# A change to a kernel

A Trainium2 kernel in raw Bass. Each change is traced through the code before it is run; then its result is given, and at the end why.

## The inputs

From the reference program:

~~~python
D_MODEL = 1024
BATCH = 1
SEQ = 1024
DEPTH = 1
DEC_BATCH = 8
DEC_SEQ = 4
PAST_LEN = 4096
PAGE_SIZE = 128
C_CONV = D_MODEL
CONV_WIDTH = 31
N_HEADS = 8
QK_NOPE = 128
QK_ROPE = 64
V_DIM = 128
Q_LORA = 384
KV_LORA = 256
ROPE_THETA = 10000.0
Q_BLOCK = 128
ATTN_SCALE = (QK_NOPE + QK_ROPE) ** -0.5
D_FF = 2816
FFN_CONV_WIDTH = 3
DN_ALPHA = (2.0 * DEPTH) ** 0.25
DN_BETA = (8.0 * DEPTH) ** -0.25
LN_EPS = 1e-5
RMS_EPS = 1e-6
SPLIT_Q = 2 * C_CONV
SPLIT_KV = SPLIT_Q + Q_LORA
SPLIT_KR = SPLIT_KV + KV_LORA
SPLIT_GATE = SPLIT_KR + QK_ROPE
IN_WIDTH = SPLIT_GATE + 2 * D_MODEL
POOL_NUM, POOL_DEN = 5, 4
kernel_name = 'hybrid_conformer_mla_convffn_deepnorm_step'
~~~

The reference program's inputs, by name, type and shape:

~~~text
x_prompt: float32 [1, 1024, 1024]
x_sample: float32 [8, 4, 1024]
cache_kv_latent: float32 [1, 320, 128, 256]
cache_k_rope: float32 [1, 320, 128, 64]
state_conv: float32 [1, 8, 30, 1024]
state_ffn_conv: float32 [1, 8, 2, 5632]
page_table: int32 [8, 32]
w_in: float32 [1, 1024, 4800]
b_in: float32 [1, 4800]
conv_dw_w: float32 [1, 31, 1024]
conv_dw_b: float32 [1, 1024]
conv_ln_g: float32 [1, 1024]
conv_ln_b: float32 [1, 1024]
w_conv_out: float32 [1, 1024, 1024]
q_norm_g: float32 [1, 384]
w_uq: float32 [1, 384, 1536]
kv_norm_g: float32 [1, 256]
w_uk: float32 [1, 256, 8, 128]
w_uv: float32 [1, 256, 8, 128]
w_mla_out: float32 [1, 1024, 1024]
w_mix_out: float32 [1, 1024, 1024]
ln1_g: float32 [1, 1024]
ln1_b: float32 [1, 1024]
w_up: float32 [1, 1024, 5632]
ffn_dw_w: float32 [1, 3, 5632]
ffn_dw_b: float32 [1, 5632]
w_down: float32 [1, 2816, 1024]
ln2_g: float32 [1, 1024]
ln2_b: float32 [1, 1024]
~~~

## The kernel

This version passes the check below. Parts that the changes do not touch are left out, as marked.

~~~python
from contextlib import ExitStack
import numpy as np
import concourse.bass as bass
from concourse import mybir
F32 = mybir.dt.float32
F32R = mybir.dt.float32r
BF16 = mybir.dt.bfloat16
I32 = mybir.dt.int32
ALU = mybir.AluOpType
ACT = mybir.ActivationFunctionType
AX = mybir.AxisListType
P = 128
D = 1024
S = 1024
NB, NT = 8, 4
NS = NB * NT
T = S + NS
CW = 31
FW = 3
H = 8
DN, DR, DV = 128, 64, 128
QL, KL = 384, 256
# ... lines 23 to 25 left out
SCALE = (DN + DR) ** -0.5
# ... lines 27 to 30 left out
C_KR = C_KV + KL
C_G = C_KR + DR
NEG = -1.0e30
MT = D // P
CH = T // 3
# ... lines 36 to 39 left out
V_A, V_GL, V_Q, V_KV, V_KR = 0, 8, 16, 19, 21
V_GA, V_GB, V_CB, V_LG, V_LB, V_QG, V_KG, V_FB = 22, 30, 38, 46, 54, 62, 65, 67
# ... lines 42 to 44 left out
def program(nc, A, O):
    ctx = ExitStack()
    with ctx:
        base0 = (nc.sbuf_base + 63) // 64 * 64
        top = nc.sbuf_usable_end
        def at(name, shape, dt, off):
            size = int(np.prod(shape[1:])) * (2 if dt == BF16 else 4)
            assert base0 + off + size <= top, (name, base0 + off + size, top)
            return nc.alloc_sbuf_tensor_at(name, shape, dt, offset=base0 + off)
        def sem(name):
            return ctx.enter_context(nc.semaphore(name))
        ident = at("ident", [P, P], F32, 0)
# ... lines 57 to 64 left out
        RAW, HL = 2, 4
        R0 = 4480
# ... lines 67 to 72 left out
        N2 = N1C + MT
        N3 = N2 + 2 * H
        N4 = N3 + MT
        N5 = N4 + MT
        XB = MT * T * 4
# ... lines 78 to 92 left out
        Z = R1 + 4 * XB
# ... lines 94 to 109 left out
        ps6 = ctx.enter_context(nc.psum_tensor("ps6", [P, 6, 512], F32))
        psx = [ps6[:, 0:3, :], ps6[:, 3:6, :]]
        pst = ctx.enter_context(nc.psum_tensor("pst", [P, 2, 512], F32))
        def acc(j):
            return psx[j % 2][:, :, 0:CH]
        def dram(name, shape):
            return nc.dram_tensor(name, shape, F32, kind="Internal").ap()
# ... lines 117 to 119 left out
        z_d = dram("z_d", [6, P, T])
        ma_d = dram("ma_d", [MT, P, T])
        xb_d = dram("xb_d", [1, T])
        wm_d = dram("wm_d", [D, D])
# ... lines 124 to 129 stand in the diff
        qnl = at("qnl", [P, 3, T], F32R, X0 + 3 * 4224)
        gab = [at(f"gab{j}", [P, T], F32, X0 + 25344 + j * 4224) for j in range(2)]
        sqb = at("sqb", [P, 5, T], F32, X0 + 33792)
        ckvh = at("ckvh", [P, 2, T], F32R, X0 + 33792)
# ... lines 134 to 141 left out
        U0 = X0 + 2 * XB
# ... lines 143 to 149 left out
        vt = at("vt", [P, H, T], F32, U0)
# ... lines 151 to 159 left out
        cnr = at("cnr", [NS, KL], F32, Z + 27136)
        mnew = at("mnew", [H * NT, NB, NS], F32, Z + 28160)
        cnT = at("cnT", [P, 2, NS], F32, Z + 29184)
        krT = at("krT", [P, NS], F32, Z + 29440)
# ... lines 164 to 167 left out
        rs = at("rs", [P, 8], F32, Z + 29824)
# ... lines 169 to 179 stand in the diff
        orw = at("orw", [P, NB, KL], F32, A0 + 24576)
        px = at("px", [P, 8, P], F32, A0 + 40960)
        qlr = at("qlr", [P, 2, KL], F32, A0 + 40960)
# ... lines 183 to 194 stand in the diff
        efb = at("efb", [NB, 4, HT], F32, A0 + 51520)
        tfb = at("tfb", [NB, 4, HT], F32, A0 + 52032)
        lfb = at("lfb", [NB, HT], F32, A0 + 52544)
        rfb = at("rfb", [NB, HT], F32, A0 + 52672)
        ffb = at("ffb", [NB, 4, HT], F32, A0 + 52800)
        qall = at("qall", [P, 3, NB, HT], F32, A0 + 55552)
        pn = at("pn", [NS, HT], F32, Z + 31904)
# ... lines 202 to 208 stand in the diff
        FK = NB * (FW - 1)
# ... lines 210 to 306 left out
        w_used = sem("weight_products_done")
# ... lines 308 to 336 left out
        qr_t = sem("q_rope_terms")
        qr_lo = sem("q_rope_lo_done")
# ... lines 339 to 346 left out
        o_read = sem("pv_read")
        va_done = sem("first_values_in_psum")
        v_lo = sem("value_lo_done")
        smp_in = sem("sample_tables_in")
# ... lines 351 to 357 stand in the diff
        ql_p = sem("q_latent_done")
        ql_c = sem("q_latent_read")
# ... lines 360 to 369 stand in the diff
        or_done = sem("sample_out_copied")
        cm_p = sem("combine_steps_tensor")
        cm_v = sem("combine_steps_vector")
# ... lines 373 to 467 left out
        PVB = (0, 1, 1, 0)
# ... lines 469 to 488 left out
        T_ADD0, T_HI0, T_LO0 = (max(x.values()) for x in (VS, AS, GS))
        RR_IN0, F_IN0 = 16 * MT, [48, 32, 32, 32] + 4 * [8 * MT]
# ... lines 491 to 497 stand in the diff
        BN = {str(t): n for t, n in ((0, 2), (1, 4), (8, 6), (2, 8), (3, 10), (4, 15), (5, 16), (6, 17), (7, 18))}
# ... lines 499 to 505 left out
        d_bank = ((ps6[:, 2, :], ps6[:, 3, :], ps6[:, 0, :], ps6[:, 1, :]),
                  (pst[:, 0, :], pst[:, 1, :], ps6[:, 4, :], ps6[:, 5, :]))
        d_tile = lambda e, t: d_bank[e % 2][t]
# ... lines 509 to 518 stand in the diff
                    ).rearrange("p (h b t) -> p b h t", h=H, b=NB)
        def query_set(x):
            return (qrl[x // (LB // 2)][:, :, x % (LB // 2), :] if x < LB else qrr[:, :, x - LB, :]
                    ).rearrange("p b (h t) -> p b h t", h=H)
# ... lines 523 to 534 left out
        def _(sp):
# ... lines 536 to 538 left out
            for t in range(9):
# ... lines 540 to 549 left out
                if t == 0:
                    sp.dma_start(ident[:, :], A["c_ident"]).then_inc(c_in, 16)
            row = lambda v: v.rearrange("l (r p) -> (l r) p", p=P)
            rows = [(0, row(A["b_in"][:, 0:C_KR])), (V_GA, row(A["b_in"][:, C_G:])),
# ... lines 554 to 607 left out
            sp.wait_ge(w_used, N1C + HL)
# ... lines 609 to 616 left out
            with sp.Fori(1, MT // 2) as i:
                for t in range(2):
                    sp.wait_ge(lo_done, 2 * i + (N1C + t + 1))
                    sp.dma_start(slot3(wraw, (N1C + t) % RAW), w_co_v[:, :, bass.ds(i * (2 * P) + t * P, P)]
                                 ).then_inc(raw_in[(N1C + t) % RAW], 16)
            uq = A["w_uq"][0].rearrange("(k p) c -> p k c", p=P)
# ... lines 623 to 628 stand in the diff
                s0, s1_ = slot3(wraw, N2), wraw[:, (N2 + 1) % RAW, 0:4 * P].rearrange("p (k n) -> p k n", k=2)
                sp.dma_start(s0[:, 0:3, :], uq[:, :, h * HQ:h * HQ + DN]).then_inc(raw_in[0], 16)
                if s == 0:
                    for e in range(2):
                        sp.dma_start(s0[:, 3:6, e * DR:(e + 1) * DR], uq[:, :, (h + e) * HQ + DN:(h + e + 1) * HQ]
                                     ).then_inc(hq_in, 16)
                sp.dma_start(s0[:, 6:8, :], uk[:, :, h * DN:(h + 1) * DN]).then_inc(hq_in, 16)
                if s == 0:
# ... lines 637 to 644 stand in the diff
            w_dn_v = A["w_down"].rearrange("l (k p) c -> p (l k) c", p=P)
            def w_next(n):
                if n < N4:
                    load(n, w_mla_v[:, :, (n - N3) * P:(n - N3 + 1) * P])
# ... lines 649 to 657 left out
            for j in range(2):
# ... lines 659 to 664 stand in the diff
            for j in range(2):
# ... lines 666 to 838 left out
        def _(act):
            def hi(n):
                act.wait_ge(raw_in[n % RAW], 16 * (n // RAW + 1))
                act.wait_ge(w_used, n + 1)
                nc.scalar.activation(whi[:, n % HL, :], wraw[:, n % RAW, :], ACT.Copy).then_inc(hi_done, 1)
# ... lines 844 to 1085 left out
            def act_second_rope(h):
                act.wait_ge(proj_done, 2 * h + 1)
                for to, p0, n in ((0, DR, DR), (DR, DR + 32, 32), (DR + 32, DR, 32)):
                    ins = nc.scalar.activation(split(qrb[to:to + n, :]), psx[0][p0:p0 + n, :, 0:CH], ACT.Copy, scale=SCALE)
                ins.then_inc(free[0], 2)
            def act_values(h, i2, r):
# ... lines 1092 to 1094 left out
                else:
                    act.wait_ge(w_used, 2 * h + (N2 + HL + 2))
                nc.scalar.activation(vh[:, 2 * r:2 * r + 2, :, :].rearrange("p k e n -> p (k e n)"), psx[r % 2][:, 2, :], ACT.Copy
                                     ).then_inc(proj_hi, 1)
            def act_exp_row(h, i):
# ... lines 1100 to 1102 left out
                nc.scalar.activation(prob_block(i, pbuf[i % 3][:, 0:n]), score_block(i), ACT.Exp, bias=nmx[:, i:i + 1],
                                     accum_out=rs[:, i:i + 1]).then_inc(free[i % 2], 1)
# ... lines 1105 to 1109 left out
            def act_prob(h, q):
                for g in range(cum(q + 1) - cum(q)):
# ... lines 1112 to 1115 left out
                    nc.scalar.activation(pth[:, 4 * g:4 * g + nb, (q % 2) * P:(q % 2 + 1) * P],
                                         pst[:, bank, 0:nb * P].rearrange("p (k n) -> p k n", n=P), ACT.Copy
# ... lines 1118 to 1125 stand in the diff
                        act_prob(h, i - 2)
                    if i:
# ... lines 1128 to 1155 left out
                else:
# ... lines 1157 to 1159 left out
                    for r in range(4):
                        act.wait_ge(ql_t, r + 1)
                        nc.scalar.activation(wukT[:, 2 * r:2 * r + 2, :, :].rearrange("p h k n -> p (h k n)"),
# ... lines 1163 to 1168 stand in the diff
            act.wait_ge(orow_r, 10)
            for piece in ("query", "rope", "key"):
# ... lines 1171 to 1173 left out
                    act_head(2 * i + s, s, True, i)
            act_head(H - 2, 0, True, H // 2 - 1)
# ... lines 1176 to 1224 stand in the diff
            values_hi((MT - 1,), slice(EARLY, S))
            act.wait_ge(cm_p, 4)
            nc.scalar.activation(ol[:, 0, :, :].rearrange("p h (b t) -> p b h t", b=NB),
                                 pst[:, 0, 0:NB * HT].rearrange("p (b h t) -> p b h t", h=H, b=NB), ACT.Copy).then_inc(cm_a, 1)
# ... lines 1229 to 1234 left out
            nc.scalar.activation(vth[:, :, S:], vt[:, :, S:], ACT.Copy).then_inc(vh_done, 1)
# ... lines 1236 to 1241 left out
            def said(ins, sem_, name, table):
                told[name] = told.get(name, 0) + 1
                assert len(told) == table[name], name
                ins.then_inc(sem_, 1)
            def step(name, ins):
                said(ins, l1_s, name, AS)
            def square(m):
# ... lines 1249 to 1252 left out
                dst = tmp[m % 2] if m else stat
# ... lines 1254 to 1266 left out
            def biased(c, k, dst):
                return nc.scalar.activation(dst[:, k, part3(c)], res[:, k, part3(c)], ACT.Identity,
                                            bias=vec[:, V_L1B + k:V_L1B + k + 1])
# ... lines 1270 to 1302 left out
            def first_tap(q, v):
                f = q + v * FT
                tap, bias = fwv[:, f:f + 1], vec[:, V_FB + f:V_FB + f + 1]
# ... lines 1306 to 1490 left out
        def _(pool):
# ... lines 1492 to 1572 left out
            for h in range(H):
                for v, w in ((0, D), (1, 4 * P)):
# ... lines 1575 to 1578 left out
                    nc.gpsimd.tensor_tensor(wlo[:, n % HL, 0:w], wraw[:, v, 0:w],
                                            whi[:, n % HL, 0:w].bitcast(F32), ALU.subtract).then_inc(lo_done, 1 + h % 2)
            kv_rows = A["cache_kv_latent"].rearrange("l g (a r) c -> (l g a) (r c)", r=8)
            kr_rows = A["cache_k_rope"].rearrange("l g (a r) c -> (l g a) (r c)", r=8)
            def gather_rope(b, g):
                if b:
                    pool.wait_ge(ct_done, 5 * (b - 1) + 1)
# ... lines 1586 to 1617 stand in the diff
                lo(n)
# ... lines 1619 to 1625 left out
            def low(c):
                for k in (1, 3, 5, 7):
                    if k < 4:
# ... lines 1629 to 1631 left out
                        nc.gpsimd.tensor_scalar(res[:, k, part3(c)], res[:, k, part3(c)], vec[:, V_L1B + k:V_L1B + k + 1],
                                                None, ALU.add).then_inc(l1_g, 1)
# ... lines 1634 to 1636 left out
                    if c == 0 and k == 1:
                        pool.wait_ge(w_used, N5 + HL)
# ... lines 1639 to 1691 left out
        def _(dve):
# ... lines 1693 to 1896 left out
            def dve_values(h, r):
                dve.wait_ge(proj_hi, 5 * h + (4 + r))
                rows = slice(2 * r, 2 * r + 2)
# ... lines 1900 to 1948 left out
            dve.sem_inc(pt_lo, 2)
# ... lines 1950 to 1957 left out
            for g in range(4):
                nc.vector.tensor_scalar(idx[:, :, g], ptb[:, :], 16.0, part[:, g:g + 1],
                                        ALU.mult, ALU.add).then_inc(idx_done, 1)
# ... lines 1961 to 1963 left out
            hbt = lambda x: x.rearrange("p (h b t) -> p b h t", h=H, b=NB)
# ... lines 1965 to 2037 stand in the diff
            def values_lo(ks, cols=slice(0, S)):
# ... lines 2039 to 2043 left out
            dve.wait_ge(cm_p, 3)
            nc.vector.tensor_copy(olr[:, 1, :], psx[1][:, 1, 0:KL]).then_inc(cm_v, 1)
            dve.wait_ge(cm_p, 4)
            nc.vector.tensor_copy(ol[:, 1, :, :].rearrange("p h (b t) -> p b h t", b=NB),
                                  pst[:, 1, 0:NB * HT].rearrange("p (b h t) -> p b h t", h=H, b=NB)).then_inc(cm_v, 1)
            values_lo((1,))
            dve.wait_ge(vs_done, 1)
            nc.vector.tensor_copy(vsr[:, 1, :], psx[1][:, 1, 0:DV]).then_inc(cm_v, 1)
            values_lo((2, 3))
            dve.wait_ge(vh_done, 2 * MT + 1)
            nc.vector.tensor_tensor(vtl[:, :, S:], vt[:, :, S:], vth[:, :, S:].bitcast(F32), ALU.subtract).then_inc(vl_done, 1)
# ... lines 2055 to 2059 left out
            for m in range(MT):
                dve.wait_ge(w_used, N3 + m + HL + 1)
# ... lines 2062 to 2068 left out
                nc.vector.tensor_tensor(mt[m % 2][:, :], mt[m % 2][:, :], stg[m % 2][:, :], ALU.add).then_inc(mg_done, 1)
# ... lines 2070 to 2212 left out
            def a_sum(x):
# ... lines 2214 to 2219 left out
                elif e == 3:
                    dve.wait_ge(ml_done, F_LO0 + x - KH + 1)
                    ins = nc.vector.tensor_tensor(kept, kept, raw, ALU.subtract)
                else:
                    dve.wait_ge(l1_v, SUM0 + x - 3 * KH + 1)
                    ins = nc.vector.tensor_tensor(raw, raw, kept, ALU.subtract)
# ... lines 2226 to 2267 left out
            def add(name, out, a, b):
# ... lines 2269 to 2302 left out
                return halves_of(t)[h] if t < 8 else yrow[0:NS, h * NH:(h + 1) * NH]
# ... lines 2304 to 2310 stand in the diff
                    dve.wait_ge(p_add, PA[f"c2{h + 1}{t - TH}"])
# ... lines 2312 to 2318 left out
            def normalise(t):
# ... lines 2320 to 2325 left out
                for h in (1, 0):
                    ins = nc.vector.scalar_tensor_tensor(out=y_out_of(t, h), in0=y_part(t, h), scalar=mv[t][0:n, 0:1],
# ... lines 2328 to 2374 left out
        def _(pe):
# ... lines 2376 to 2692 left out
            pe.sem_inc(t_done, 3)
            pe.sem_inc(pv_done, 1)
# ... lines 2695 to 2707 left out
            pe.wait_ge(ql_r, 4)
            pe.wait_ge(free[0], U2[0] + 6 * H + 1)
            pe.wait_ge(free[1], U2[1] + 5 * H + 1)
            pe.wait_ge(o_read, 4 * H + 2)
            for half in range(2):
                for x in range(4):
                    h = 4 * half + x
# ... lines 2715 to 2790 stand in the diff
                    for w in (whi, wlo):
                        nc.tensor.matmul(psx[0][:, c, 0:CH], slot3(w, N3)[:, k, :], vth[:, k, part3(c)],
                                         start=k == 0 and w is whi, stop=False)
            def mla_lo(cs_, ks):
                for k in ks:
                    pe.wait_ge(vl_done, max(MT // 2 + 1 if 2 in cs_ else 0, k + (1 if k < MT // 2 else 2)))
                    for c in cs_:
# ... lines 2798 to 2815 stand in the diff
                    b = 4 * half + x
                    last = nc.tensor.matmul(psx[1][x * HT:(x + 1) * HT, half, 0:KL], selb[:, b, :], orw[:, b, :],
                                            start=True, stop=True)
# ... lines 2819 to 2825 stand in the diff
            last.then_inc(cm_p, 1)
# ... lines 2827 to 2833 stand in the diff
                        h = 4 * half + x
                        last = nc.tensor.matmul(psx[1][x * NS:(x + 1) * NS, half, 0:DV], ol[:, k, h, :],
                                                wuvp[:, k, h * DV:(h + 1) * DV], start=k == 0, stop=k == 1)
# ... lines 2837 to 2843 stand in the diff
            mla_lo((0, 1), range(0, 2))
# ... lines 2845 to 2851 left out
            def step(name, ins):
                told[name] = 1
                assert len(told) == PS[name], name
                ins.then_inc(l1_p, 1)
# ... lines 2856 to 3000 left out
            def down_step(e, t, k):
                x = e * KH + k
                j, s = x % FR, b_slot(x)
                if t == 0:
                    pe.wait_ge(ml_done, F_LO0 + x + 1)
# ... lines 3006 to 3010 left out
            def sample_parts(e, g):
                ks = SAMPLE_KS[g]
                if g == 0:
                    if e == 0:
                        pe.wait_ge(mg_done, UP_V0 + 7 * (NP - 1) + 6)
# ... lines 3016 to 3030 left out
            def sample_end():
# ... lines 3032 to 3038 stand in the diff
                        nc.tensor.matmul(out[:, m * P:(m + 1) * P], rrs[:, TH * h + m, :], ident[:, :],
# ... lines 3040 to 3042 left out
                    last.then_inc(ql_p, 1)
# ... lines 3044 to 3076 left out
def constants():
# ... lines 3078 to 3083 left out
    new = np.full((NS, NB, H, NT), NEG, np.float32)
# ... lines 3085 to 3091 left out
def kernel(**inputs):
# ... lines 3093 to 3095 left out
    arrays, ins, outs = {}, {}, {}
    for name, a in [(n, inputs[n]) for n in _INS] + list(constants().items()):
# ... lines 3098 to 3101 left out
        ins[name] = nc.dram_tensor(f"in_{name}", a.shape, mybir.dt.from_np(a.dtype), kind="ExternalInput").ap()
    for name, shape in _OUTS:
        outs[name] = nc.dram_tensor(f"out_{name}", shape, F32, kind="ExternalOutput").ap()
# ... lines 3105 to 3107 left out
~~~

## The check

Each version is built for the chip and then run in the instruction-level simulator with its race detector on. The run must end, and the outputs must be finite and agree with the reference within bounds. A version can fail by a data race, a semaphore race, a deadlock, NaN or inf, wrong values, a read of memory that it has not written, or a refusal by the build. The simulator fills memory that was never written with NaN and refuses most reads of bytes that still belong to an earlier tile.

## Change 1, to the kernel above

~~~diff
--- before.py
+++ after.py
@@ -124,6 +124,7 @@
         xr_d = dram("xr_d", [MT, P, T])
         f_d = dram("f_d", [FT, P, T])
         s3_d = dram("s3_d", [FT // 2, P, S // 2])
+        vt_d = dram("vt_d", [H, P, S])
         tw_d = dram("tw_d", [FT // 2, 4, P, D // 2])
         X0 = R1
         zbuf = at("zbuf", [P, 6, T], F32, X0)
@@ -169,11 +170,11 @@
         rinv = at("rinv", [P, 8], F32, Z + 29856)
         HT = H * NT
         NTL = PAST // P
-        cb = [at(f"cb{j}", [P, NTL, KL], F32, X0 + j * 32768) for j in range(2)]
+        cb = [at(f"cb{j}", [P, NTL, KL], F32, (X0, X0 + 32768, U0)[j]) for j in range(3)]
+        vst = at("vst", [P, 2 * P], F32, U0 + 32768)
         A0 = U0 + XB
         QD, LB, RB = 32, KL // 32, DR // 32
-        ctb = [at(f"ct{g}", [P, LB, NTL // 4, QD], F32, (R0 + 8192, R0 + 24576, A0, A0 + 8192)[g]) for g in range(4)]
-        ctr = at("ctr", [P, RB, NTL, QD], F32, A0 + 16384)
+        ct = [at(f"ct{x}", [P, 2, NTL, QD], F32, (R0 + 8192, R0 + 24576, A0, A0 + 8192, A0 + 16384)[x]) for x in range(5)]
         qrl = [at(f"qrl{x}", [P, NB, LB // 2, HT], F32, (R0 + 20480, R0 + 36864)[x]) for x in range(2)]
         qrr = at("qrr", [P, NB, RB, HT], F32, X0 + 65536)
         kb = at("kb", [P, NTL, DR], F32, A0 + 32768)
@@ -183,12 +184,9 @@
         selb = at("selb", [P, NB, HT], F32, A0 + 40960)
         olr = at("olr", [P, 2, KL], F32, A0 + 41984)
         vsr = at("vsr", [P, 2, DV], F32, A0 + 40960)
-        ex = at("ex", [P, 2 * 512 + NS], F32, A0 + 45056)
-        sn = at("sn", [P, NS], F32, A0 + 50432)
-        mxc = at("mxc", [P, 2], F32, A0 + 50560)
+        ex = at("ex", [P, 9, 4, QD], F32, A0 + 45056)
         nmg = at("nmg", [P, NB], F32, A0 + 50624)
-        lsg = at("lsg", [P, 2, NB], F32, A0 + 50688)
-        ltg = at("ltg", [P, NB], F32, A0 + 50752)
+        lsg = at("lsg", [P, NB], F32, A0 + 50688)
         fac = at("fac", [P, NB], F32, A0 + 50816)
         nmb = at("nmb", [NB, HT], F32, A0 + 50880)
         dfb = at("dfb", [NB, 4, HT], F32, A0 + 51008)
@@ -202,7 +200,7 @@
         sel = at("sel", [P, HT], F32, Z + 32032)
         kr8 = at("kr8", [NS, DR], F32, Z + 31904)
         assert N3 % HL == 2
-        wukp = at("wukp", [P, 2, H * DN], F32, X0 + 25344)
+        wukp = at("wukp", [P, 2, H * DN], F32, X0 + 59136)
         wukT = at("wukT", [P, H, 2, P], F32, A0 + 16384)
         ol = at("ol", [P, 2, H, NS], F32, X0 + 65536)
         wuvp = at("wuvp", [P, 2, H * DV], F32, A0 + 16384)
@@ -351,7 +349,7 @@
         idx_done = sem("page_rows_known")
         wuk_in = sem("w_uk_in")
         wuv_in = sem("w_uv_in")
-        c_in_q = [[sem(f"cache{j}_in{g}") for g in range(4)] for j in range(2)]
+        c_in_q = [[sem(f"cache{j}_in{g}") for g in range(4)] for j in range(3)]
         k_in = [sem(f"cache_rope_in{g}") for g in range(4)]
         ql_t = sem("w_uk_or_sample_down_parts_in_psum")
         ql_r = sem("w_uk_or_sample_down_parts_read")
@@ -360,10 +358,10 @@
         qc_done = sem("sample_queries_set")
         ct_done = sem("cache_transposed")
         sc_done = sem("sample_scores_done")
+        vt_out = sem("values_out")
+        vt_in = sem("values_reloaded")
         mf_done = sem("sample_max_done")
         ex_done = sem("sample_exp_done")
-        nw_done = sem("new_scores_done")
-        nw_read = sem("new_scores_read")
         spt_done = sem("sample_prob_transposed")
         spt_a = sem("sample_prob_copied_by_scalar")
         spv_done = sem("sample_pv_steps")
@@ -491,7 +489,7 @@
         S3_0, SUM0, RS0, RD0 = T_ADD0 + 8, T_ADD0 + 8 + KH, T_HI0 + 8, T_LO0 + 4
         RS = {n: RS0 + j + 1 for j, n in enumerate(("11", "22", "samples", "12", "21"))}
         TW_IN, TW_C, TW_OUT = 32 * KH, 4 * KH, 16 * KH
-        UP_V0, UP_A0, F_HI0, F_LO0, SP_T0, SP_C0 = MT, MT, 2 * MT + 1, MT, 4, 12
+        UP_V0, UP_A0, F_HI0, F_LO0, SP_T0, SP_C0 = MT, MT, 2 * MT + 1, MT, 4, 18
         part3 = lambda c: slice(c * CH, (c + 1) * CH)
         Y_TURN = (0, 1, 8, 2, 3, 4, 5, 6, 7)
         YV = count(" ".join(f"s{t} a{t} r{t} b{t}0 b{t}1" for t in Y_TURN))
@@ -509,10 +507,11 @@
         d_parts = lambda e: d_bank[(e + 1) % 2][TH - 1]
         halves_of = lambda t: ((acc_b[:, t, :], acc_d[:, t, :]) if t < TH else
                                (acc_a[:, t - TH, :], acc_c[:, t - TH, :]))
-        S4 = ps6[:, 1:5, 0:NTL // 4 * QD]
-        NEW = ps6[:, 0, :]
-        Q_SETS = 6
-        W = psx[1][:, 2, :]
+        KG = NTL // 4 * QD
+        S4 = ps6[:, 1:5, 0:KG + QD]
+        NEW = ps6[0:HT, 1, KG:KG + NS]
+        W = (ps6[:, 0, :], ps6[:, 5, :])
+        TURNED = lambda b: pst[:, :, :] if b < NB - 1 else psx[1][:, 0:2, :]
         EARLY = 2 * CH
         def set_in_psum(x):
             return (ps6[:, 2 + x // 2, x % 2 * 256:(x % 2 + 1) * 256] if x < LB else ps6[:, 0, (x - LB) * 256:(x - LB + 1) * 256]
@@ -623,6 +622,10 @@
             uk = A["w_uk"][0].rearrange("(k p) h n -> p k (h n)", p=P)
             uv = A["w_uv"][0].rearrange("(k p) h n -> p k (h n)", p=P)
             HQ = DN + DR
+            def values_out(h):
+                for a_ in range(4):
+                    sp.wait_ge(o_read, 4 * h + a_ + 3)
+                    sp.dma_start(vt_d[h, :, a_ * 2 * P:(a_ + 1) * 2 * P], vst[:, :]).then_inc(vt_out, 16)
             for h in range(H):
                 s = h % 2
                 sp.wait_ge(lo_done, 2 * h + (N2 + 1))
@@ -637,8 +640,13 @@
                     sp.wait_ge(lo_done, 2 * h + (N2 + 2))
                     for k in range(2):
                         sp.dma_start(s1_[:, k, :], uv[:, k, h * DV:(h + 2) * DV]).then_inc(raw_in[1], 16)
+                if h >= 2:
+                    values_out(h - 2)
+            values_out(H - 2)
             sp.wait_ge(qr_t, 3 * H)
+            sp.wait_ge(qr_lo, H)
             sp.dma_start(wukp[:, :, :], uk).then_inc(wuk_in, 16)
+            values_out(H - 1)
             wv = lambda name: A[name].rearrange("l (k p) c -> p (l k) c", p=P)
             w_mla_v, w_up_v = wv("w_mla_out"), wv("w_up")
             w_mix_v = wm_d.rearrange("(k p) c -> p k c", p=P)
@@ -659,6 +667,9 @@
                 sp.wait_ge(xt_out[j], 16 * (MT // 2))
             w_next(N3)
             w_next(N3 + 1)
+            sp.wait_ge(vt_out, 16 * (4 * H + 1))
+            sp.wait_ge(spv_done, NB - 2)
+            sp.dma_start(vt[:, :, 0:S], vt_d.rearrange("h p n -> p h n")).then_inc(vt_in, 16)
             sp.wait_ge(vs_done, 1)
             sp.wait_ge(ma_out[0], 16 * (MT // 2 + 1))
             sp.wait_ge(ma_out[1], 16 * (MT // 2 + 1))
@@ -1118,8 +1129,8 @@
                                          ).then_inc(pt_hi, 1)
             def act_out(h, a_):
                 act.wait_ge(pv_done, 4 * h + (a_ + 2))
-                nc.scalar.activation(vt[:, bass.ds(h, 1), a_ * 2 * P:(a_ + 1) * 2 * P].rearrange("p o n -> p (o n)"),
-                                     psx[PVB[a_]][:, 2, 0:2 * P], ACT.Copy).then_inc(o_read, 1)
+                act.wait_ge(vt_out, 64 * h + (16 * a_ + 16))
+                nc.scalar.activation(vst[:, :], psx[PVB[a_]][:, 2, 0:2 * P], ACT.Copy).then_inc(o_read, 1)
             def act_head(h, s, more, i2):
                 for i in range(8):
                     if i in (2, 3, 5, 7):
@@ -1163,6 +1174,7 @@
                                              psx[r // 2][:, r % 2, :], ACT.Copy).then_inc(ql_r, 1)
                 act_out(h, 3)
             act.sem_inc(o_read, 2)
+            act.sem_inc(vt_out, 16)
             q, n = ring["ya7"]
             act.wait_ge(free[q], n + 2)
             act_second_rope(0)
@@ -1176,49 +1188,52 @@
             act_head(H - 1, 1, False, H // 2 - 1)
             act.wait_ge(pv_done, 4 * H + 1)
             def act_exp(b):
-                act.wait_ge(mf_done, 3 * b + 3)
+                act.wait_ge(mf_done, b + 1)
                 if b:
                     act.wait_ge(spt_done, b)
-                by_slot = lambda x: x.rearrange("p (t i k) -> p i t k", i=4, k=QD)
-                nc.scalar.activation(by_slot(ex[:, 0:1024]), S4.rearrange("p i (t k) -> p i t k", k=QD), ACT.Exp,
-                                     bias=nmg[:, b:b + 1], accum_out=lsg[:, 0, b:b + 1])
-                nc.scalar.activation(ex[:, 1024:], sn[:, :], ACT.Exp, bias=nmg[:, b:b + 1],
-                                     accum_out=lsg[:, 1, b:b + 1]).then_inc(ex_done, 1)
-            def prob_copies(b, turned, new):
+                nc.scalar.activation(ex[:, :, :, :].rearrange("p t i k -> p i t k"), S4.rearrange("p i (t k) -> p i t k", k=QD),
+                                     ACT.Exp, bias=nmg[:, b:b + 1], accum_out=lsg[:, b:b + 1]).then_inc(ex_done, 1)
+            def prob_copies(b):
                 act.wait_ge(spt_done, b + 1)
                 if b:
                     act.wait_ge(spv_done, b)
                 for x in range(2):
-                    ins = nc.scalar.activation(px[:, 4 * x:4 * x + 4, :].rearrange("p t q -> p (t q)"), turned[:, x, :], ACT.Copy)
+                    ins = nc.scalar.activation(px[:, 4 * x:4 * x + 4, :].rearrange("p t q -> p (t q)"), TURNED(b)[:, x, :], ACT.Copy)
                     if x == 0:
                         ins.then_inc(spt_a, 1)
-                nc.scalar.activation(pn[:, :], new[0:NS, P:P + HT], ACT.Copy).then_inc(spt_a, 1)
+                nc.scalar.activation(pn[:, :], W[b % 2][0:NS, KL:KL + HT], ACT.Copy).then_inc(spt_a, 1)
+            def out_copy(b):
+                act.wait_ge(spv_done, b + 1)
+                nc.scalar.activation(orw[:, b, :], W[b % 2][:, 0:KL], ACT.Copy).then_inc(or_done, 1)
             def values_hi(ks, cols):
                 for k in ks:
                     nc.scalar.activation(vth[:, k, cols], vt[:, k, cols], ACT.Copy).then_inc(vh_done, 1)
             act.wait_ge(ql_p, 1)
-            nc.scalar.activation(qlr[:, 0, :], psx[0][:, 0, 0:KL], ACT.Copy).then_inc(ql_r, 1)
-            act.wait_ge(ql_p, 2)
-            nc.scalar.activation(qall[:, 1, :, :].rearrange("p b (h t) -> p b h t", h=H),
-                                 pst[:, 1, 0:H * NS].rearrange("p (h b t) -> p b h t", h=H, b=NB), ACT.Copy).then_inc(ql_r, 1)
-            act.wait_ge(ql_p, 3)
-            for x in range(LB // 2):
+            for half in range(2):
+                nc.scalar.activation(qlr[:, half, :], psx[0][:, half, 0:KL], ACT.Copy).then_inc(ql_r, 1)
+            for x in range(LB + RB):
+                if x % 2 == 0:
+                    act.wait_ge(ql_p, x // 2 + 2)
                 nc.scalar.activation(query_set(x), set_in_psum(x), ACT.Copy).then_inc(ql_r, 1)
-            for x in range(RB):
-                nc.scalar.activation(query_set(LB + x), set_in_psum(LB + x), ACT.Copy).then_inc(ql_r, 1)
+            act.wait_ge(ql_p, 7)
+            for k in range(2):
+                nc.scalar.activation(qall[:, k, :, :].rearrange("p b (h t) -> p b h t", h=H),
+                                     pst[:, k, 0:H * NS].rearrange("p (h b t) -> p b h t", h=H, b=NB), ACT.Copy).then_inc(ql_r, 1)
             for b in range(NB):
                 act_exp(b)
                 if b == NB - 1:
                     act.dma_start(wuvp[:, :, :], A["w_uv"][0].rearrange("(k p) h n -> p k (h n)", p=P)).then_inc(wuv_in, 16)
-                    hi(N3 + 1)
-                prob_copies(b, *((pst, NEW) if b < NB - 1 else (psx[1], pst[:, 1, :])))
-                if b == 0:
+                prob_copies(b)
+                if b:
+                    out_copy(b - 1)
+                if b == 1:
                     hi(N3)
-                if b == NB - 2:
-                    act.wait_ge(spv_done, NB - 1)
-                    values_hi(range(MT), slice(0, EARLY))
-            act.wait_ge(cm_v, 3)
+            act.wait_ge(vt_in, 16)
+            values_hi(range(2), slice(0, EARLY))
+            act.wait_ge(cm_v, 2)
             nc.scalar.activation(efb[:, :, :], dfb[:, :, :], ACT.Exp).then_inc(cm_a, 1)
+            values_hi(range(2, MT), slice(0, EARLY))
+            hi(N3 + 1)
             values_hi(range(MT - 1), slice(EARLY, S))
             act.wait_ge(cm_p, 3)
             nc.scalar.activation(olr[:, 0, :], psx[1][:, 0, 0:KL], ACT.Copy).then_inc(cm_a, 1)
@@ -1586,32 +1601,37 @@
                 pool.indirect_dma_start(kb[:, 8 * g:8 * g + 8, :].rearrange("p t c -> p (t c)"), None, kr_rows,
                                         bass.IndirectOffsetOnAxis(ap=idx[:, b, g:g + 1], axis=0)).then_inc(k_in[g], 16)
             def gather_latent(b, g):
-                if b >= 2:
-                    pool.wait_ge(spv_done, b - 1)
-                pool.indirect_dma_start(cb[b % 2][:, 8 * g:8 * g + 8, :].rearrange("p t c -> p (t c)"), None, kv_rows,
+                if b >= 3:
+                    pool.wait_ge(spv_done, b - 2)
+                pool.indirect_dma_start(cb[b % 3][:, 8 * g:8 * g + 8, :].rearrange("p t c -> p (t c)"), None, kv_rows,
                                         bass.IndirectOffsetOnAxis(ap=idx[:, b, g:g + 1], axis=0)
-                                        ).then_inc(c_in_q[b % 2][g], 16)
+                                        ).then_inc(c_in_q[b % 3][g], 16)
             pool.wait_ge(idx_done, 4)
-            pool.wait_ge(w_used, N2 + HL + 2 * H)
             pool.wait_ge(orow_out[0], 32 * 5)
             pool.wait_ge(orow_out[1], 32 * 4)
             for g in range(4):
+                gather_latent(2, g)
+            pool.wait_ge(w_used, N2 + HL + 2 * H)
+            pool.wait_ge(qr_t, 3 * H)
+            for g in range(4):
                 gather_rope(0, g)
+            gather_latent(0, 2)
+            gather_latent(0, 3)
+            gather_latent(1, 0)
+            gather_latent(1, 1)
             pool.wait_ge(s_done, 8 * H)
-            for g in range(3):
-                gather_latent(0, g)
+            gather_latent(0, 0)
+            gather_latent(0, 1)
+            gather_latent(1, 2)
             pool.wait_ge(ql_t, 4)
-            gather_latent(0, 3)
+            gather_latent(1, 3)
             for b in range(1, NB):
-                if b == 1:
+                for g in range(4):
+                    gather_rope(b, g)
+                if b >= 3:
                     for g in range(4):
                         gather_latent(b, g)
-                for g in range(4):
-                    gather_rope(b, g)
-                if b > 1:
-                    for g in range(4):
-                        gather_latent(b, g)
-                if b == 2:
+                if b == 4:
                     lo(N3)
             lo(N3 + 1)
             for n in range(N3 + 2, N5 + 2):
@@ -1965,73 +1985,58 @@
             nc.vector.tensor_copy(qall[:, 2, :, :].rearrange("p b (h t) -> p b h t", h=H),
                                   hbt(qsr[:, :, :].rearrange("p h n -> p (h n)"))).then_inc(ql_c, 1)
             nc.vector.memset(krT[DR:P, :], 0.0).then_inc(qc_done, 1)
-            nc.vector.memset(sn[:, :], NEG).then_inc(qc_done, 1)
             nc.vector.reduce_sum(sel[:, :], ident[:, :].rearrange("p (r q) -> p q r", q=HT), axis=AX.X).then_inc(ql_c, 1)
-            dve.wait_ge(ql_p, 1)
-            nc.vector.tensor_copy(qlr[:, 1, :], psx[0][:, 1, 0:KL]).then_inc(ql_c, 1)
-            dve.wait_ge(ql_p, 2)
-            nc.vector.tensor_copy(qall[:, 0, :, :].rearrange("p b (h t) -> p b h t", h=H),
-                                  hbt(pst[:, 0, 0:H * NS])).then_inc(ql_c, 1)
-            def turn_rope(b):
+            def turn(b, x):
                 if b:
-                    dve.wait_ge(sc_done, b)
-                for g in range(4):
-                    dve.wait_ge(k_in[g], 16 * (b + 1))
-                nc.vector.transpose(ctr[:, :, :, :], kb[:, :, :].rearrange("p t (j k) -> p j t k", k=QD)).then_inc(ct_done, 1)
-            def turn_latent(b, g):
-                dve.wait_ge(c_in_q[b % 2][g], 16 * (b // 2 + 1))
-                nc.vector.transpose(ctb[g][:, :, :, :], cb[b % 2][:, 8 * g:8 * g + 8, :].rearrange("p t (j k) -> p j t k", k=QD)
-                                    ).then_inc(ct_done, 1)
-            def new_scores(b):
-                dve.wait_ge(nw_done, b + 1)
+                    dve.wait_ge(sc_done, 5 * (b - 1) + x + 1)
+                if x == 0:
+                    for g in range(4):
+                        dve.wait_ge(k_in[g], 16 * (b + 1))
+                    rows = kb[:, :, :]
+                else:
+                    for g in range(4):
+                        dve.wait_ge(c_in_q[b % 3][g], 16 * (b // 3 + 1))
+                    rows = cb[b % 3][:, :, (x - 1) * 2 * QD:x * 2 * QD]
+                nc.vector.transpose(ct[x][:, :, :, :], rows.rearrange("p t (j k) -> p j t k", k=QD)).then_inc(ct_done, 1)
+            def group_max(b):
+                dve.wait_ge(sc_done, 5 * b + 5)
+                nc.vector.reduce_max(nmg[:, b:b + 1], S4, axis=AX.XY, negate=True).then_inc(mf_done, 1)
+            for x in range(4):
+                turn(0, x)
+            dve.wait_ge(ql_r, 6 + LB)
+            nc.vector.memset(S4[:, :, KG:KG + QD], NEG).then_inc(qc_done, 1)
+            turn(0, 4)
+            for b in range(NB):
                 if b:
-                    dve.wait_ge(ex_done, b)
-                nc.vector.tensor_tensor(sn[0:HT, :], NEW[0:HT, 0:NS], mnew[:, b, :], ALU.add).then_inc(nw_read, 1)
-                dve.wait_ge(nw_read, b + 1)
-                nc.vector.reduce_max(mxc[:, 1:2], sn[:, :], axis=AX.X).then_inc(mf_done, 1)
-            def group_max(b):
-                dve.wait_ge(sc_done, b + 1)
-                nc.vector.reduce_max(mxc[:, 0:1], S4, axis=AX.XY).then_inc(mf_done, 1)
-                dve.wait_ge(mf_done, 3 * b + 2)
-                nc.vector.reduce_max(nmg[:, b:b + 1], mxc[:, :], axis=AX.X, negate=True).then_inc(mf_done, 1)
+                    for x in range(1, 5):
+                        turn(b, x)
+                if b < NB - 1:
+                    turn(b + 1, 0)
+                group_max(b)
             def out_copy(b):
                 dve.wait_ge(spv_done, b + 1)
-                nc.vector.tensor_copy(orw[:, b, :], W[:, 0:KL]).then_inc(or_done, 1)
-            dve.wait_ge(ql_p, 3)
-            for x in range(LB // 2, LB):
-                nc.vector.tensor_copy(query_set(x), set_in_psum(x)).then_inc(qc_done, 1)
-            for b in range(NB):
-                turn_rope(b)
-                for g in range(3):
-                    turn_latent(b, g)
-                new_scores(b)
-                if b:
-                    out_copy(b - 1)
-                turn_latent(b, 3)
-                group_max(b)
-            dve.wait_ge(ex_done, NB)
-            nc.vector.tensor_tensor(ltg[:, :], lsg[:, 0, :], lsg[:, 1, :], ALU.add).then_inc(cm_v, 1)
+                nc.vector.tensor_copy(orw[:, b, :], W[b % 2][:, 0:KL]).then_inc(or_done, 1)
             dve.wait_ge(cm_p, 1)
             maxes, sums = (pst[0:NB, 0, k * P:(k + 1) * P] for k in range(2))
             nc.vector.tensor_reduce(out=nmb[:, :], in_=maxes.rearrange("b (j q) -> b q j", q=HT), axis=AX.X, op=ALU.min
                                     ).then_inc(cm_v, 1)
-            dve.wait_ge(cm_v, 2)
+            dve.wait_ge(cm_v, 1)
             over_groups = lambda x: x[:, :].unsqueeze(1).to_broadcast([NB, 4, HT])
             nc.vector.tensor_tensor(dfb[:, :, :], over_groups(nmb), maxes.rearrange("b (j q) -> b j q", q=HT), ALU.subtract
                                     ).then_inc(cm_v, 1)
             dve.wait_ge(cm_a, 1)
             nc.vector.tensor_tensor(tfb[:, :, :], efb[:, :, :], sums.rearrange("b (j q) -> b j q", q=HT), ALU.mult
                                     ).then_inc(cm_v, 1)
+            dve.wait_ge(cm_v, 3)
+            nc.vector.reduce_sum(lfb[:, :], tfb[:, :, :].rearrange("b j q -> b q j"), axis=AX.X).then_inc(cm_v, 1)
             dve.wait_ge(cm_v, 4)
-            nc.vector.reduce_sum(lfb[:, :], tfb[:, :, :].rearrange("b j q -> b q j"), axis=AX.X).then_inc(cm_v, 1)
+            nc.vector.reciprocal(rfb[:, :], lfb[:, :]).then_inc(cm_v, 1)
             dve.wait_ge(cm_v, 5)
-            nc.vector.reciprocal(rfb[:, :], lfb[:, :]).then_inc(cm_v, 1)
-            dve.wait_ge(cm_v, 6)
             nc.vector.tensor_tensor(ffb[:, :, :], efb[:, :, :], over_groups(rfb), ALU.mult).then_inc(cm_v, 1)
             dve.wait_ge(cm_p, 2)
             nc.vector.tensor_copy(fac[:, :], pst[:, 1, 0:NB]).then_inc(cm_v, 1)
             out_copy(NB - 1)
-            dve.wait_ge(cm_v, 8)
+            dve.wait_ge(cm_v, 7)
             over_q = lambda x: x.unsqueeze(2).to_broadcast([P, NB, HT])
             nc.vector.tensor_tensor(selb[:, :, :], sel[:, :].unsqueeze(1).to_broadcast([P, NB, HT]), over_q(fac[:, :]),
                                     ALU.mult).then_inc(cm_v, 1)
@@ -2304,7 +2309,7 @@
             def half_stats(t, h):
                 n = tile_n(t)
                 if t == 8:
-                    dve.wait_ge(ql_p, 3 + h + 1)
+                    dve.wait_ge(ql_p, 7 + h + 1)
                 elif t < TH:
                     dve.wait_ge(p_add, PA[f"c1{h + 1}{t}"])
                 else:
@@ -2715,76 +2720,72 @@
                     last = nc.tensor.matmul(psx[0][x * NS:(x + 1) * NS, half, 0:KL], qsn[:, h, :],
                                             wukT[:, h, :, :].rearrange("p k n -> p (k n)"), start=True, stop=True)
             last.then_inc(ql_p, 1)
-            pe.wait_ge(ql_r, 5)
-            pe.wait_ge(ql_c, 3)
-            for half in range(2):
-                for k in range(2):
-                    last = nc.tensor.transpose(pst[:, k, half * P:(half + 1) * P], qlr[:, half, k * P:(k + 1) * P], ident[:, :])
-            last.then_inc(ql_p, 1)
+            pe.wait_ge(ql_r, 6)
             for x in range(LB):
                 for half in range(2):
                     c = x % 2 * 256 + half * P
                     for i in range(4):
-                        nc.tensor.matmul(ps6[i * QD:(i + 1) * QD, 2 + x // 2, c:c + P], qlr[:, half, x * QD:(x + 1) * QD],
-                                         ident[:, :], start=True, stop=True)
+                        last = nc.tensor.matmul(ps6[i * QD:(i + 1) * QD, 2 + x // 2, c:c + P],
+                                                qlr[:, half, x * QD:(x + 1) * QD], ident[:, :], start=True, stop=True)
+                if x % 2:
+                    last.then_inc(ql_p, 1)
             pe.wait_ge(qr_t, 3 * H)
             for x in range(RB):
                 for i in range(4):
                     last = nc.tensor.matmul(ps6[i * QD:(i + 1) * QD, 0, x * 256:(x + 1) * 256], ident[:, x * QD:(x + 1) * QD],
                                             qsr[:, :, :].rearrange("p h n -> p (h n)"), start=True, stop=True)
             last.then_inc(ql_p, 1)
-            pe.wait_ge(ql_c, 4)
-            pe.wait_ge(ql_r, 12)
-            pe.wait_ge(qc_done, Q_SETS)
+            for half in range(2):
+                for k in range(2):
+                    last = nc.tensor.transpose(pst[:, k, half * P:(half + 1) * P], qlr[:, half, k * P:(k + 1) * P], ident[:, :])
+            last.then_inc(ql_p, 1)
+            pe.wait_ge(ql_c, 1)
+            pe.wait_ge(qc_done, 2)
+            pe.wait_ge(ql_r, 18)
             def head(b):
-                if b:
-                    pe.wait_ge(spt_a, 2 * b)
-                dst = NEW[0:HT, 0:NS]
                 for k in range(2):
-                    nc.tensor.matmul(dst, qall[:, k, b, :], cnT[:, k, :], start=k == 0, stop=False)
-                nc.tensor.matmul(dst, qall[:, 2, b, :], krT[:, :], start=False, stop=True).then_inc(nw_done, 1)
-            def scores(b):
-                for step, x in enumerate((*range(LB, LB + RB), *range(LB))):
-                    if step == 0:
-                        pe.wait_ge(ct_done, 5 * b + 1)
-                    if step == RB:
-                        pe.wait_ge(ct_done, 5 * b + 5)
+                    nc.tensor.matmul(NEW, qall[:, k, b, :], cnT[:, k, :], start=k == 0, stop=False)
+                nc.tensor.matmul(NEW, qall[:, 2, b, :], krT[:, :], start=False, stop=False)
+                nc.tensor.matmul(NEW, ident[0:HT, 0:HT], mnew[:, b, :], start=False, stop=True)
+            def scores(b, x):
+                pe.wait_ge(ct_done, 5 * b + x + 1)
+                for j in range(2):
                     for g in range(4):
                         for i in range(4):
                             rows = slice(i * QD, (i + 1) * QD)
-                            if x < LB:
-                                w, keys = qrl[x // (LB // 2)][rows, b, x % (LB // 2), :], ctb[g][rows, x, :, :]
-                            else:
-                                w, keys = qrr[rows, b, x - LB, :], ctr[rows, x - LB, 8 * g:8 * g + 8, :]
-                            last = nc.tensor.matmul(S4[g * HT:(g + 1) * HT, i, :], w, keys.rearrange("p t k -> p (t k)"),
-                                                    start=step == 0, stop=step == LB + RB - 1)
+                            y = 2 * (x - 1) + j
+                            w = qrl[y // (LB // 2)][rows, b, y % (LB // 2), :] if x else qrr[rows, b, j, :]
+                            last = nc.tensor.matmul(S4[g * HT:(g + 1) * HT, i, 0:KG], w,
+                                                    ct[x][rows, j, 8 * g:8 * g + 8, :].rearrange("p t k -> p (t k)"),
+                                                    start=x + j == 0, stop=x == 4 and j == 1)
                 last.then_inc(sc_done, 1)
-            def prob_turn(b, turned, new):
+            def prob_turn(b):
                 pe.wait_ge(ex_done, b + 1)
-                pe.wait_ge(nw_read, b + 1)
                 if b:
                     pe.wait_ge(spt_a, 2 * b)
+                if b >= 2:
+                    pe.wait_ge(or_done, b - 1)
                 for t in range(8):
-                    nc.tensor.transpose(turned[:, t // 4, (t % 4) * P:(t % 4 + 1) * P], ex[:, t * P:(t + 1) * P],
-                                        ident[:, :])
-                nc.tensor.transpose(new[0:NS, P:2 * P], ex[:, 1024:], ident[:, :]).then_inc(spt_done, 1)
+                    nc.tensor.transpose(TURNED(b)[:, t // 4, (t % 4) * P:(t % 4 + 1) * P],
+                                        ex[:, t, :, :].rearrange("p i k -> p (i k)"), ident[:, :])
+                nc.tensor.transpose(W[b % 2][0:NS, KL:KL + P], ex[:, 8, 0, :], ident[:, :]).then_inc(spt_done, 1)
             def values(b):
+                out = W[b % 2]
                 pe.wait_ge(spt_a, 2 * b + 1)
-                if b:
-                    pe.wait_ge(or_done, b)
                 for t in range(8):
                     if t == 4:
                         pe.wait_ge(spt_a, 2 * b + 2)
                     for g in range(4):
-                        nc.tensor.matmul(W[g * HT:(g + 1) * HT, 0:KL], px[:, t, g * HT:(g + 1) * HT], cb[b % 2][:, 8 * g + t, :],
+                        nc.tensor.matmul(out[g * HT:(g + 1) * HT, 0:KL], px[:, t, g * HT:(g + 1) * HT], cb[b % 3][:, 8 * g + t, :],
                                          start=t == 0, stop=t == 7 and g > 0)
-                nc.tensor.matmul(W[0:HT, 0:KL], pn[:, :], cnr[:, :], start=False, stop=True).then_inc(spv_done, 1)
+                nc.tensor.matmul(out[0:HT, 0:KL], pn[:, :], cnr[:, :], start=False, stop=True).then_inc(spv_done, 1)
             for b in range(NB):
+                head(b)
+                for x in range(5):
+                    scores(b, x)
                 if b:
-                    prob_turn(b - 1, pst, NEW)
                     values(b - 1)
-                head(b)
-                scores(b)
+                prob_turn(b)
             def mla_hi(c, ks):
                 for k in ks:
                     pe.wait_ge(vh_done, 2 * MT + 1 if c == 2 else k + 1)
@@ -2798,18 +2799,16 @@
                         last = nc.tensor.matmul(psx[0][:, c, 0:CH], slot3(whi, N3)[:, k, :], vtl[:, k, part3(c)],
                                                 start=False, stop=k == KT - 1)
                 return last
+            nc.tensor.transpose(pst[0:NB, 0, 0:P], nmg[:, :], ident[:, :])
+            nc.tensor.transpose(pst[0:NB, 0, P:2 * P], lsg[:, :], ident[:, :]).then_inc(cm_p, 1)
+            values(NB - 1)
+            pe.wait_ge(cm_v, 6)
+            nc.tensor.transpose(pst[:, 1, 0:NB], ffb[:, :, :].rearrange("b j q -> b (j q)"), ident[0:NB, 0:NB]).then_inc(cm_p, 1)
             pe.wait_ge(lo_done, N3 + RAW + 1)
-            pe.wait_ge(nw_read, NB)
+            pe.wait_ge(or_done, NB - 1)
             mla_hi(0, range(KT))
-            prob_turn(NB - 1, psx[1], pst[:, 1, :])
-            pe.wait_ge(cm_v, 1)
-            nc.tensor.transpose(pst[0:NB, 0, 0:P], nmg[:, :], ident[:, :])
-            nc.tensor.transpose(pst[0:NB, 0, P:2 * P], ltg[:, :], ident[:, :]).then_inc(cm_p, 1)
-            values(NB - 1)
-            pe.wait_ge(cm_v, 7)
-            nc.tensor.transpose(pst[:, 1, 0:NB], ffb[:, :, :].rearrange("b j q -> b (j q)"), ident[0:NB, 0:NB]).then_inc(cm_p, 1)
             mla_hi(1, range(0, 3))
-            pe.wait_ge(cm_v, 9)
+            pe.wait_ge(cm_v, 8)
             pe.wait_ge(or_done, NB)
             for half in range(2):
                 for x in range(4):
@@ -2819,7 +2818,7 @@
             last.then_inc(cm_p, 1)
             mla_hi(1, range(3, 5))
             pe.wait_ge(cm_a, 2)
-            pe.wait_ge(cm_v, 10)
+            pe.wait_ge(cm_v, 9)
             for half in range(2):
                 for k in range(2):
                     last = nc.tensor.transpose(pst[:, k, half * P:(half + 1) * P], olr[:, half, k * P:(k + 1) * P], ident[:, :])
@@ -2827,7 +2826,7 @@
             mla_hi(1, range(5, 7))
             pe.wait_ge(wuv_in, 16)
             pe.wait_ge(cm_a, 3)
-            pe.wait_ge(cm_v, 11)
+            pe.wait_ge(cm_v, 10)
             for half in range(2):
                 for k in range(2):
                     for x in range(4):
@@ -2837,7 +2836,7 @@
             last.then_inc(vs_done, 1)
             mla_hi(1, (7,))
             pe.wait_ge(cm_a, 4)
-            pe.wait_ge(cm_v, 12)
+            pe.wait_ge(cm_v, 11)
             for half in range(2):
                 last = nc.tensor.transpose(pst[:, 0, half * P:(half + 1) * P], vsr[:, half, :], ident[:, :])
             last.then_inc(vs_done, 1)
@@ -3032,7 +3031,7 @@
                 pe.wait_ge(p_add, PA["c121"])
                 pe.wait_ge(ql_r, SP_C0 + 4)
                 pe.wait_ge(l1_s, RS["samples"])
-                pe.wait_ge(ql_c, 5)
+                pe.wait_ge(ql_c, 3)
                 for h in range(2):
                     out = d_tile(4, h)[0:NS, :]
                     for m in range(TH):
~~~

### Trace

1. Hunks in order.
- `vt_d` is a new DRAM buffer. `cb` grows to three slots, the third at U0 (vt's bytes). `vst` sits at U0+32768. `ct` replaces `ctb` and `ctr`. `ex` becomes [P,9,4,32]; `sn`, `mxc`, `ltg` go; `wukp` moves to X0+59136.
- Semaphores: `vt_out` and `vt_in` are added, `nw_done` and `nw_read` removed. `SP_C0` becomes 18.
- PSUM: `S4` is banks 1–4 with columns 0:288. `NEW` is bank 1, partitions 0:32, columns 256:288. `W` is banks 0 and 5. `TURNED` is pst, or ps6 banks 3 and 4 for b = 7.
- SP: attention values go through `vst` to `vt_d` and are reloaded into `vt`.
- ACT: `act_out`, `act_exp`, `prob_copies`, `out_copy` and the query copies change.
- Pool: the gather order changes, with three slots.
- DVE: `turn`, the memset and `group_max` change, and `cm_v` is renumbered.
- PE: `head`, `scores`, `prob_turn` and `values` change, as do the final waits.

2. Sizes: NTL = 32, KG = 8·32 = 256, HT = NS = QD = 32, LB = 8, RB = 2. `vst` ends at U0+33792 = U0+XB, where A0 starts. `cb[2]` ends at U0+32768, so the two only touch. `ex` takes 9·128·4 = 4608 bytes, A0+45056 to A0+49664, below `nmg`. The SBUF total does not grow.

3. Does the value path count correctly? `act.sem_inc(o_read, 2)` and `act.sem_inc(vt_out, 16)` come first. For h=0, a_=0 ACT needs vt_out 16, which it has; its copy makes o_read 3, and SP waits `4 * h + a_ + 3` = 3. SP's store makes vt_out 32, the need of a_=1. The last total is 16·33, and SP waits `16 * (4 * H + 1)` = 528. One transfer is in flight at a time, so the full 16 means landed. Whether SP blocking in `values_out(h - 2)` before loading head h+1 can starve ACT's `hi` depends on left-out lines of `act_head`; nothing is concluded there.

4. Is `vt` reloaded over live `cb[2]`? That slot serves b = 2 and 5. values(5) raises spv_done to 6, and the reload waits `spv_done, NB - 2` = 6. The stores from `vst` are awaited too. ACT's `values_hi` waits vt_in 16. Closed.

5. Can a gather overwrite `wukp`? It spans X0+59136 to X0+67328. `cb[1]` quarter 3 begins at X0+32768+24576 = X0+57344 and is the only quarter touching it; `gather_latent(1, 3)` follows `pool.wait_ge(ql_t, 4)`. `qrr` at X0+65536 is written only after ql_p 6, later than the turns of W_UK. Closed. The regions under the early gathers belong partly to left-out allocations.

6. Query copies. ql_p: 1 for the latent queries, 2–5 for bank pairs, 6 for rope, 7 for the transposes. ACT waits `x // 2 + 2`: x=0 gives 2, x=6 gives 5, x=8 gives 6. ql_r: 4 + 2 + 10 + 2 = 18, which agrees with PE's 18 and `SP_C0`. Bank 2+x//2 is read only after both its sets are written, so no same-bank overlap there. `half_stats` then waits 8 and 9, the next two. ql_c has two increments before its later one, so 3 is right.

7. Is the NEG memset early? It waits ql_r 14, after all eight sets of banks 2–5 are copied; bank 0's rope sets are outside S4. PE's `qc_done, 2` orders `head(0)` behind it. `head` opens with start in bank 1, quadrant 0. scores' start clears that bank's bits, not its data, as the Trainium skill's PSUM page says, so NEW survives. `head(b)` for b ≥ 1 follows prob_turn(b-1), which waits ex_done b, so the exp's read is over.

8. Turning pipeline. ct_done order is turn(0,0..4), turn(1,0), turn(1,1..4), and so on: count 5b+x+1, as PE waits. turn(b,x) waits sc_done 5(b-1)+x+1, the last reader of `ct[x]`. group_max(0) waits 5, and those scores need only earlier turns. Third-slot gathers for b=3 wait spv_done 1, made by values(0), which needs scores(1) whose gathers are issued earlier. No cycle appears.

9. `cm_v`: nmb 1, dfb 2, tfb 3, lfb 4, rfb 5, ffb 6, fac 7, selb 8, olr 9, ol 10, vsr 11. All printed waits agree. or_done has ACT's seven and DVE's eighth; bank 0 is free for `mla_hi(0)` at 7.

10. Now the new place of the last transpose. `prob_turn` writes `W[b % 2][0:NS, KL:KL + P]`, partitions 0:32, columns 256:384 of the bank that values(b) will use. ACT reads it with `pn[:, :], W[b % 2][0:NS, KL:KL + HT]`, raising spt_a to 2b+2. Question: can values(b) write that bank during this read?
`values` waits only `spt_a, 2 * b + 1`, raised by the first `px` copy (x == 0). It then issues t = 0..3 with `out[g * HT:(g + 1) * HT, 0:KL]`; g = 0 is partitions 0:32 of the same bank. The wait for 2b+2 comes at `if t == 4`.

11. Does something else order them? For b = 7, bank 5: prob_turn(7) is followed by two small transposes into pst bank 0, behind ex_done already met, then values(7) at spt_a 15. ACT at that moment still has the x = 1 copy and then the `pn` copy to run. PE meanwhile issues 16 matmuls of 256 columns, four of them into quadrant 0 of bank 5. Nothing holds them.
For b = 0, values(0) comes after head(1) and scores(1, x), but those wait only ct_done, raised by DVE, which waits sc_done and gathers, none of them behind the `pn` copy. The old `pe.wait_ge(spt_a, 2*b)` in `head` is removed. Before the change, `pn` came from bank 0 or pst bank 1 while W was bank 5, so the split wait was harmless.

12. Disjoint columns do not help: the PSUM page states that a TensorE write and a ScalarE read in one bank and 32-partition quadrant collide whatever the columns, and are to be guarded by bank and quadrant.

13. Remaining neighbours: `out_copy(b-1)` reads the other W bank while prob_turn(b) writes its own; prob_turn(b) for b ≥ 2 waits or_done b-1. TURNED(7) in banks 3 and 4 follows ex_done 8. These close.

14. Weighing: counts, addresses and arithmetic hold where printed. The fault met first is ACT's `pn` read against values(b)'s first four steps in the same bank and quadrant, unordered at every b and probably overlapping in time at b = 7. The values would be right in byte terms, so the expected report is a PSUM bank conflict. The residual doubts are the left-out attention lines and how finely the checker looks at banks.

Verdict before the run: it fails with a data race (chance of passing: 14 in 100).

### Result

The version failed with a data race.

~~~text
PsumBankConflict: PSUM bank conflict (core 0): PE WRITE(ps6) and the earlier Activation READ(ps6) both use PSUM bank 0, partitions 0-31, and nothing orders them: the earlier instruction is Activation instruction #613 and engine PE is only synchronized with Activation instructions through #611.
Prior Instruction I-2646 : ACT Activation out=[dt.float32@pn_173_set:[[32, 32], [1, 32]]] in=[dt.float32@ps6_set+256:[[3072, 32], [1, 32]], 0, 1, 0] func=ActivationFunctionType.Copy  update:S[sample_prob_copied_by_scalar]++1
Current Instruction I-15466 :  PE Matmult wait:S[sample_prob_copied_by_scalar]>=1 out=[dt.float32@ps6_set:[[3072, 32], [1, 256]]] in=[dt.float32@cb0_142_set:[[8192, 128], [1, 256]], dt.float32@px_156_set:[[1024, 128], [1, 32]]] start_tensor_calc=True stop_tensor_calc=False tile_size=(128, 32) tile_position=(0, 0) 
~~~

## Trying a fix

Steps 10 and 11 found this: Activation #613, the `pn` copy of b = 0, reads bank 0, partitions 0-31, while PE's wait `>=1` reaches only #611, the first `px` copy. The repair can put the `pn` read before the first count; copying `pn` first keeps the split wait.

~~~diff
--- before.py
+++ after.py
@@ -1198,9 +1198,8 @@
                 if b:
                     act.wait_ge(spv_done, b)
+                nc.scalar.activation(pn[:, :], W[b % 2][0:NS, KL:KL + HT], ACT.Copy)
                 for x in range(2):
-                    ins = nc.scalar.activation(px[:, 4 * x:4 * x + 4, :].rearrange("p t q -> p (t q)"), TURNED(b)[:, x, :], ACT.Copy)
-                    if x == 0:
-                        ins.then_inc(spt_a, 1)
-                nc.scalar.activation(pn[:, :], W[b % 2][0:NS, KL:KL + HT], ACT.Copy).then_inc(spt_a, 1)
+                    nc.scalar.activation(px[:, 4 * x:4 * x + 4, :].rearrange("p t q -> p (t q)"), TURNED(b)[:, x, :], ACT.Copy
+                                         ).then_inc(spt_a, 1)
             def out_copy(b):
                 act.wait_ge(spv_done, b + 1)
~~~

The count 2b+1 now comes after the `pn` read on the same engine, so the first write of `values(b)` follows it in both banks. Each b still adds two counts, and 2b+2 covers the second `px` half. `pn` is still written only after `spv_done` b. The remaining risk is a fault after `values(0)` that this stop hid: the reload of `vt`, the slot reuse or the tail's renumbered waits, which all close where printed. Chance of passing: 82 in 100.

The patched version passed the check.

The run confirms that the bank conflict is gone and that no later fault fails the check; the patched version was not run on a chip. The patch cures the fault: `pn` is read before the first `spt_a` count. It gives up starting `values(b)` before the `pn` copy, but keeps the overlap with the second `px` copy. Raising the first wait in `values` to `2 * b + 2` would also serve, at the price of that overlap.

## Why change 1 failed

Before the change, `pn` was read from `NEW` (bank 0) or pst bank 1, while W was bank 5, so the same split wait was harmless. A chip could raise PSUM_COLLISION and corrupt data where the accesses overlap, likeliest at b = 7 (not run).

The trace in hindsight. The forecast was right, by the real cause. Steps 10 to 12 decided it. One slip: step 8 calls the b = 3 gathers third-slot, but `cb[b % 3]` sends them to `cb[0]`, the first slot; its wait on spv_done 1 and its conclusion hold. Recounted: ql_r 4+2+10+2 = 18, vt_out 16·33 = 528, `cm_v` 1 to 11, or_done 7+1, `ex` 4608 bytes, `wukp` ending at X0+67328. Steps 3 and 5 left points to lines left out (`act_head`, other allocations). The patched version settles that none of these fails the check; the message itself shows how finely the checker looks, by bank and partitions with the columns disjoint.

To carry over. When a change moves a small PSUM result into a bank that a later matmul writes, check that the matmul's first write is ordered, by its own wait or by another chain of waits, after the last access of another engine to that bank and quadrant, disjoint columns included, and not just after the copies that make its operands.
